# A change to a kernel

A Trainium2 kernel in Tile. Each change is traced through the code before it is run; then its result is given, and at the end why.

## The inputs

From the reference program:

~~~python
D_MODEL = 1024
BATCH = 1
SEQ = 512
DEPTH = 1
EPS = 1e-6
D_FF = 2816
MLA_HEADS = 8
MLA_Q_RANK = 384
MLA_KV_RANK = 256
MLA_NOPE = 64
MLA_ROPE = 32
MLA_V = 64
MLA_THETA = 10000.0
MLA_WIDTH = MLA_HEADS * MLA_V
DIL_HEADS = 8
DIL_HEAD_DIM = 64
DIL_PATTERNS = ((128, 1), (512, 4), (2048, 16))
DIL_WIDTH = DIL_HEADS * DIL_HEAD_DIM
ROPE_THETA = 500000.0
ROPE_DIM = DIL_HEAD_DIM // 4
N_BRANCH = 2
Q_BLOCK = 128
NEG = -1e30
IN_SPLITS = (MLA_Q_RANK, MLA_KV_RANK, MLA_ROPE, DIL_WIDTH, DIL_WIDTH, DIL_WIDTH, N_BRANCH * D_MODEL)
IN_DIM = int(sum(IN_SPLITS))
DEPTH_2 = 2
CHUNK = 64
N_MIXERS = 2
N_LAYERS_A = (DEPTH_2 + N_MIXERS - 1) // N_MIXERS
N_LAYERS_B = DEPTH_2 // N_MIXERS
CONV_A_WIDTH = 31
CONV_B_WIDTH = 3
N_GROUPS = 4
EXPERTS_PER_GROUP = 8
N_EXPERTS = N_GROUPS * EXPERTS_PER_GROUP
TOP_K = 2
D_EXPERT = D_MODEL // 2
ROUTE_BLOCK = 128
ALPHA = (2.0 * DEPTH_2) ** 0.25
BETA = (8.0 * DEPTH_2) ** -0.25
LN_EPS = 1e-5
_drawn_inputs = setup_inputs
def setup_inputs(seed=0):
    out = dict(first_inputs(seed))
    for name, value in second_inputs(seed + 1).items():
        if name != "x":
            out[name + "_2"] = value
    return out
def setup_inputs(seed=0):
    import zlib
    import numpy as np
    out = dict(_drawn_inputs(seed))
    spreads = {}
    factors = {'a_b_in_2': 8.0,
     'a_b_dw_2': 8.0,
     'a_ln_g_2': 8.0,
     'a_ln_b_2': 8.0,
     'a_b_out_2': 4.026,
     'ffn_ln_g_2': 2.944,
     'ffn_ln_b_2': 3.198,
     'r_b_group_2': 4.534,
     'r_b_expert_2': 5.727}
    for name, (base, spread) in spreads.items():
        noise = np.random.default_rng([zlib.crc32(name.encode()), seed]).standard_normal(out[name].shape)
        drawn = base * np.exp(spread * noise) if base else spread * noise
        out[name] = __import__('jax').numpy.asarray(drawn.astype(out[name].dtype))
    for name, factor in factors.items():
        out[name] = (out[name] * factor).astype(out[name].dtype)
    return out
~~~

## The kernel

This version passes the check below. Parts that the changes do not touch are left out, as marked.

~~~python
import math
from contextlib import ExitStack
import numpy as np
import concourse.bass as bass
import concourse.tile as tile
from concourse import mybir
from concourse.bass import ds
from concourse._compat import with_exitstack
F32 = mybir.dt.float32
F32R = mybir.dt.float32r
BF = mybir.dt.bfloat16
I32 = mybir.dt.int32
# ... lines 13 to 16 left out
P = 128
T = 512
D = 1024
DC = 8
DFF = 2816
EPS = 1e-6
# ... lines 23 to 25 left out
NSLAB = 22
# ... lines 27 to 42 left out
def layout(inp):
    r = {}
    def tiles(w, order=None, width=256):
# ... lines 46 to 75 left out
    for l in range(2):
        r[f"ada{l}"] = tiles(inp["ada_w_2"][l])
    r["a_in"], r["a_out"] = tiles(inp["a_w_in_2"][0]), tiles(inp["a_w_out_2"][0])
    r["b_in"], r["b_out"] = tiles(inp["b_w_in_2"][0]), tiles(inp["b_w_out_2"][0])
# ... lines 80 to 87 stand in the diff
    c = {}
    ident = np.eye(P, dtype=f)
    tri = np.triu(np.ones((P, P), f), 1)
    rot = np.zeros((P, P), f)
# ... lines 92 to 99 left out
    tabs = []
# ... lines 101 to 116 left out
    for r in range(P):
# ... lines 118 to 123 left out
        else:
            v[r] = (0, 0, 0, 1)
# ... lines 126 to 136 stand in the diff
    rows = np.zeros((3, T), f)
    rows[0] = j
    rows[2, :128] = (j[:128] // 64) * T + j[:128] % 64
    rows[1, :32] = np.arange(32)
    rows[1, 32:64] = np.arange(32) * T
    rows[1, 64:68] = np.arange(4)
# ... lines 143 to 149 stand in the diff
        self.n = nslab
    def job(self, fn, alloc=(), free=(), blocks=(), pieces=(), splits=None):
        self.jobs.append(dict(fn=fn, alloc=list(alloc), free=list(free), blocks=list(blocks), pieces=list(pieces)))
        return len(self.jobs) - 1
# ... lines 154 to 157 left out
        for j, job in enumerate(self.jobs):
# ... lines 159 to 164 left out
        for nme, b in born.items():
            for t in range(b, J):
                use[t] += 1
        for job in self.jobs:
# ... lines 169 to 171 left out
        for j, job in enumerate(self.jobs):
# ... lines 173 to 204 left out
def body(ctx, tc, A, out, stop=99, dbg=None):
    nc = tc.nc
    vec, act, pe, pool, sp = nc.vector, nc.scalar, nc.tensor, nc.gpsimd, nc.sync
    drv = Drv(NSLAB)
# ... lines 209 to 215 stand in the diff
    uid = [0]
    def nm(s):
        uid[0] += 1
        return f"{s}_{uid[0]}"
    def w_(dt=F32, shape=(P, T)):
        return wk.tile(list(shape), dt, name=nm("w"), tag="w")
    def s_(n=16, dt=F32):
        return sm.tile([P, n], dt, name=nm("s"), tag="s")
    def mm_():
        return mmp.tile([P, T], F32, name=nm("mm"), tag="mm")
    def ax_():
        return axp.tile([P, T], F32, name=nm("ax"), tag="ax")
# ... lines 228 to 230 left out
        S[name] = slab.tile(list(shape), dt, name=nm(name), tag="slab")
# ... lines 232 to 239 left out
        t = slab.tile([P, 2, b["kc"], P], F32R, name=nm("hl"), tag="slab")
# ... lines 241 to 247 left out
    def piece(name, src, kc, ncols=256):
        return dict(name=name, src=src, n=kc * ncols, pat="p (k n) -> p k n", dim=dict(k=kc))
    def blk(p, kc, c0, fn=None):
# ... lines 251 to 253 left out
        for job in drv.jobs:
# ... lines 255 to 263 left out
    def gemm(blocks, xh, xl, psums):
        kc = blocks[0]["kc"]
        for k in range(kc):
            for b, ps in zip(blocks, psums):
                h, l = xh(k), xl(k)
                pe.matmul(ps, b["hi"][:, k, :], h, start=(k == 0), stop=False)
                pe.matmul(ps, b["hi"][:, k, :], l, start=False, stop=False)
# ... lines 271 to 285 stand in the diff
    cact = cp.tile([P, 8], F32, name="cact")
    hpost = cp.tile([P, 16], F32, name="hpost")
    lncol = cp.tile([P, 3, 4, 8], F32, name="lncol")
# ... lines 289 to 294 left out
    def mod_cols():
        flush()
        vec.tensor_tensor(gb, mods1[:, 0, 16:24], cols[:, VOFF["a_b_out_2"] : VOFF["a_b_out_2"] + 8], ALU.mult)
        for i, (g, b, l, lm, base) in enumerate(LNS):
            gc = cols[:, VOFF[g] + 8 * l : VOFF[g] + 8 * l + 8]
            bc = cols[:, VOFF[b] + 8 * l : VOFF[b] + 8 * l + 8]
            sc, sh = mods1[:, lm, base + 8 : base + 16], mods[:, lm, base : base + 8]
            vec.tensor_tensor(lncol[:, i, 0, :], gc, sc, ALU.mult)
            vec.tensor_tensor(lncol[:, i, 1, :], bc, sc, ALU.mult)
# ... lines 304 to 311 stand in the diff
            pe.matmul(ps[:, t : t + 1], ssum[:, t * P : (t + 1) * P], onesf[:, 0:1], start=True, stop=True)
        return ps[:, 0:4]
    def bcast(c4):
        pb = ax_()
        for t in range(4):
            pe.transpose(pb[:, t * P : (t + 1) * P], c4[:, t : t + 1].to_broadcast([P, P]), ident)
        r = w_()
        act.activation(r, pb, AF.Copy)
        return r
    def rstd_cols(ssum, n, eps):
        ps = token_cols(ssum)
# ... lines 323 to 329 left out
    class Sum:
        def __init__(self, eng=None):
            self.t = None
            self.eng = eng or vec
        def add(self, x):
            if self.t is None:
                self.t = x
            else:
                n = w_()
                self.eng.tensor_tensor(n, self.t, x, op=ALU.add)
                self.t = n
# ... lines 341 to 344 left out
    def H(c):
        return S[f"h{c // 4}"][:, c % 4, :]
# ... lines 347 to 350 left out
    SH4 = (P, 4, T)
    XAL = [(f"{a}{i}", SH4, F32R) for a in ("xh", "xl") for i in (0, 1)]
    XFR = [a[0] for a in XAL]
    def prep_rms(c, g, sq):
        x = H(c)
        act.activation(XH(c), x, AF.Copy, scale=g)
        vec.scalar_tensor_tensor(XL(c), x, g, f32(XH(c)), op0=ALU.mult, op1=ALU.subtract)
# ... lines 358 to 364 left out
    st = {}
    def start():
        act.dma_start(cols, A["cols"])
        xv = A["xT"].rearrange("(c p) t -> p c t", p=P)
# ... lines 369 to 376 left out
    drv.job(start, alloc=[("h0", SH4, F32), ("h1", SH4, F32)])
    late_ = []
    def flush():
        todo = late_[:]
        late_.clear()
        for f in todo:
            f()
# ... lines 384 to 402 left out
        act.dma_start(t, bass.AP(tensor=pos.tensor, offset=pos.offset, ap=[[0, P], [1, T]]))
# ... lines 404 to 418 left out
        vec.tensor_scalar(kk, kk, M, M, op0=ALU.add, op1=ALU.subtract)
        for cc in (C1, C2, C3):
            vec.scalar_tensor_tensor(a, kk, -cc, a, op0=ALU.mult, op1=ALU.add)
        vec.tensor_scalar(a, a, tabc(i, 1), PI_LO, op0=ALU.add, op1=ALU.min)
# ... lines 423 to 532 left out
        drv.job(fn, alloc=list(alloc), free=[f"{tag}f0", f"{tag}f1"] + list(frees))
# ... lines 534 to 542 left out
    def dump(name):
        if dbg and name in dbg:
            def fn():
                for c in range(DC):
                    sp.dma_start(dbg[name][c * P : (c + 1) * P, :], H(c))
            drv.job(fn)
# ... lines 549 to 560 left out
    drv.job(first_prep, alloc=XAL)
# ... lines 562 to 572 left out
    def tblk(arr, j, kc=DC, width=256):
# ... lines 574 to 576 left out
    def gjob(bl, xh, xl, evac, alloc=(), free=()):
# ... lines 578 to 583 left out
        drv.job(fn, alloc=alloc, free=free, blocks=bl)
    def proj(js, evac, alloc=(), free=()):
        gjob([tblk("w_in", j) for j in js], XH, XL, evac, alloc, free)
    def to_tok(src, dst, j):
        pt = ax_()
# ... lines 589 to 593 left out
        vec.tensor_tensor(t, ps, st["R"], ALU.mult)
# ... lines 595 to 621 left out
            vec.tensor_tensor(t, S["tab"][:, 1 + i, :], st["R"], ALU.mult)
# ... lines 623 to 632 left out
            vec.scalar_tensor_tensor(q0, ps, sc, st["R"], op0=ALU.mult, op1=ALU.mult)
# ... lines 634 to 645 left out
            vec.tensor_tensor(t, ps, st["R"], ALU.mult)
# ... lines 647 to 675 left out
             lambda i, ps, h0=h0: vec.tensor_tensor(Qt(h0 + i), ps, S["tab"][:, i % 2, :], ALU.mult),
# ... lines 677 to 704 left out
        for kc in range(4):
# ... lines 706 to 713 left out
        vn, on = ("vd", "ob") if i < 8 else ("va", "oa")
        j = (i % 8) // 2
        po = mm_()
        for kc in range(4):
# ... lines 718 to 725 left out
    drv.job(ld_mask, alloc=[("mask", SH4, F32)])
# ... lines 727 to 753 left out
        drv.job(fn, alloc=al, free=fr)
    dump2("oah", "oah")
    dump2("obh", "obh")
    YAL = [(f"{a}{i}", SH4, F32R) for a in ("yh", "yl") for i in (0, 1)]
    YFR = [a[0] for a in YAL]
# ... lines 759 to 766 left out
        def ev_g(i, ps, c=c):
            t = w_()
            vec.tensor_tensor(t, ps, st["R"], ALU.mult)
# ... lines 770 to 783 left out
        drv.job(fn1, blocks=bl, free=["oah", "oal", "obh", "obl"] if c == 7 else [])
    def simple_out(arr, xh, xl, evac, frees, alloc):
        for a, b in ((0, 4), (4, 6), (6, 8)):
            gjob([tblk(arr, j) for j in range(a, b)], xh, xl, lambda i, ps, a=a: evac(a + i, ps),
                 alloc=alloc if a == 0 else [], free=frees if b == 8 else [])
# ... lines 789 to 794 left out
    simple_out("w_out", YH, YL, ev_mix, YFR, [("mf0", SH4, F32), ("mf1", SH4, F32)])
    post_rms("m", lambda c: col("mix_post_g", c), rms_next("ffn2_pre_g"), alloc=XAL)
    dump("h2")
# ... lines 798 to 803 stand in the diff
        drv.job(side, pieces=pc, alloc=al)
    drv.job(mod_cols)
# ... lines 806 to 809 left out
    dump("h3")
    if stop <= 3:
# ... lines 812 to 832 stand in the diff
            vec.tensor_tensor(m, v[:, 0:4], v[:, 0:4], ALU.mult)
            vec.tensor_tensor(m, v[:, 4:8], m, ALU.subtract)
# ... lines 835 to 843 stand in the diff
            (pool if c % 2 else vec).tensor_tensor(z, z, self.N, op=ALU.add)
            return z
    def CV(c):
        return S[f"cv{c // 4}"][:, c % 4, :]
    def conv_a():
# ... lines 849 to 856 left out
        drv.job(zero, alloc=[(n, (P, w), F32) for n, w in (("ua0", 1564), ("ub0", 1620), ("ua1", 1564), ("ub1", 1620))])
# ... lines 858 to 861 left out
        def conv(c):
# ... lines 863 to 875 left out
                    vec.tensor_tensor(o, o, st["ln"].sh, ALU.subtract)
# ... lines 877 to 879 left out
                vec.scalar_tensor_tensor(o, ps, b, st["ln"].sh, op0=ALU.add, op1=ALU.subtract)
                st["ln"].add(o)
        for c in range(DC + 1):
            bl = [tblk("a_in", c), tblk("a_in", 8 + c)] if c < DC else []
            def fn(c=c, bl=bl):
                if c < DC:
# ... lines 886 to 893 stand in the diff
                    act.activation(sg, ps[1], AF.Sigmoid, bias=col("a_b_in_2", 8 + c))
                    vec.scalar_tensor_tensor(u, ps[0], col("a_b_in_2", c), sg, op0=ALU.add, op1=ALU.mult)
                    taps(c)
                    for g in range(4):
                        for k in range(4):
# ... lines 899 to 901 left out
                            if (4 * g + k) % 8 < 5:
# ... lines 903 to 934 stand in the diff
            def fn(c=c, bl=bl):
                ps = [mm_() for _ in bl]
# ... lines 937 to 944 left out
                for j in (1, 2):
                    vec.scalar_tensor_tensor(o, up[:, j : j + T], col("b_w_dw_2", 8 * j + c), o, op0=ALU.mult, op1=ALU.add)
                vec.tensor_tensor(o, ps[0], o, ALU.mult)
                to_y(c, o)
# ... lines 949 to 999 stand in the diff
        W1 = wkA[:, 0:128].rearrange("p (t n) -> p t n", t=4)
# ... lines 1001 to 1003 left out
        gm, gs, gi = s_(4), s_(4), s_(4)
        vec.tensor_reduce(gm, G, axis=AX.X, op=ALU.max)
# ... lines 1006 to 1011 left out
        vec.tensor_reduce(gs, W4b, axis=AX.X, op=ALU.add)
        vec.tensor_scalar(w4, w4, 0.0, BIGI, op0=ALU.is_lt, op1=ALU.mult)
# ... lines 1014 to 1016 left out
        vec.tensor_reduce(gi, W4, axis=AX.X, op=ALU.min)
        vec.tensor_tensor(W4, i4, b3(gi, 4), ALU.not_equal)
        vec.tensor_scalar(w4, w4, NEG, None, op0=ALU.mult)
        W4x = w4.rearrange("p (t n o) -> p t n o", t=4, o=1).to_broadcast([P, 4, 4, 8])
        vec.tensor_tensor(W1.rearrange("p t (g e) -> p t g e", g=4), E.rearrange("p t (g e) -> p t g e", g=4), W4x, ALU.add)
        m1, m2, e1 = s_(4), s_(4), s_(4)
# ... lines 1023 to 1038 left out
        vec.tensor_scalar(q, e, 1.0, None, op0=ALU.add)
# ... lines 1040 to 1070 left out
        vec.tensor_scalar(fi, fl, 64.0, None, op0=ALU.is_gt)
        rb["flag"] = fi
        for i in range(4):
            pb = ax_()
# ... lines 1075 to 1091 stand in the diff
        ix = s_(1, I32)
        j1 = w_()
        for i in range(2):
            vec.scalar_tensor_tensor(j1, rw[:, i, :], sc, tokr, op0=ALU.is_equal, op1=ALU.mult, accum_out=wc[:, i : i + 1])
        vec.tensor_tensor(ix, wc[:, 0:1], wc[:, 1:2], ALU.add)
        return ix
    def slot_weight(sc):
        rw = S["rowsl"]
        wc = s_(4)
        j1 = w_()
        for i in range(2):
            vec.scalar_tensor_tensor(j1, rw[:, i, :], sc, rw[:, 2 + i, :], op0=ALU.is_equal, op1=ALU.mult,
                                     accum_out=wc[:, i : i + 1])
        vec.tensor_tensor(wc[:, 2:3], wc[:, 0:1], wc[:, 1:2], ALU.add)
        return wc[:, 2:3]
    def slot_onehot(sc, pt):
        rw = S["rowsl"]
        vec.tensor_scalar(pt, rw[:, 0, :], sc, None, op0=ALU.is_equal)
        vec.scalar_tensor_tensor(pt, rw[:, 1, :], sc, f32(pt), op0=ALU.is_equal, op1=ALU.add)
# ... lines 1111 to 1126 stand in the diff
            for ps, w in ((pg, wts[0:2]), (pu, wts[2:4])):
                for s in range(2):
                    o = k * P + 64 * s
                    pe.matmul(ps[64 * s : 64 * s + 64, :], xe[:, 1, o : o + 64], w[s][:, k4, :],
                              start=(k == 0), stop=(k == DC - 1))
    def hidden_a(pg, pu):
# ... lines 1133 to 1140 stand in the diff
        for k in range(4):
            pe.transpose(pt[:, k * P : (k + 1) * P], hd[:, k * P : (k + 1) * P], ident)
        act.activation(ht, pt, AF.Copy)
    def down(half, ht, wts, pd):
        for k2 in range(2):
            k = 2 * half + k2
            for n in range(2):
                for s in range(2):
                    pe.matmul(pd[n][64 * s : 64 * s + 64, :], ht[:, k * P + 64 * s : k * P + 64 * s + 64],
                              wts[s][:, k2, n * T : (n + 1) * T], start=(k == 0), stop=(k == 3))
    def weigh(pd, wc, ye):
        for n in range(2):
            a = slice(n * T, (n + 1) * T)
            act.activation(ye[:, 0, a], pd[n], AF.Copy, scale=wc)
            vec.scalar_tensor_tensor(ye[:, 1, a], pd[n], wc, f32(ye[:, 0, a]), op0=ALU.mult, op1=ALU.subtract)
    def combine(l, ptile, ye, each=None):
        for c in range(DC):
            py = mm_()
            for i in range(2):
                pe.matmul(py, ye[:, i, c * P : (c + 1) * P], ptile, start=(i == 0), stop=(i == 1))
            vec.scalar_tensor_tensor(H(c), py, mod(l, 40 + c, True), H(c), op0=ALU.mult, op1=ALU.add)
            if each:
# ... lines 1163 to 1169 stand in the diff
        hidden_b(hidden_a(pg, pu), ht)
    def whole_b(l, sc, ye, wd, ht):
        wc = slot_weight(sc)
        pt = w_(F32R)
        slot_onehot(sc, pt)
        pd = [mm_(), mm_()]
        for h in range(2):
            down(h, ht, wd[h], pd)
        weigh(pd, wc, ye)
        combine(l, pt, ye)
    def moe(l, last):
        eg, eu, ed = A["e_w_gate_2"][l], A["e_w_up_2"][l], A["e_w_down_2"][l]
# ... lines 1182 to 1285 stand in the diff
            for i in range(MAXB):
                vec.tensor_scalar(tmp, cum, float(i), None, op0=ALU.is_le)
# ... lines 1288 to 1290 left out
            vec.tensor_scalar(eid, eid, 31.0, None, op0=ALU.min)
            it = rows[:, 128 : 128 + MAXB]
# ... lines 1293 to 1334 stand in the diff
                    o = w_()
                    act.activation(o, z, AF.Identity, bias=col("ffn_ln_b_2", 8 + c), scale=col("ffn_ln_g_2", 8 + c))
                    sp.dma_start(out[c * P : (c + 1) * P, :], o)
                else:
                    t = w_()
                    vec.tensor_scalar(t, z, lnc(1, 0, c), lnc(1, 1, c), op0=ALU.mult, op1=ALU.add)
                    act.activation(XH(c), t, AF.Copy)
# ... lines 1342 to 1357 stand in the diff
    "x", "positions", "ffn1_pre_g", "ffn1_post_g", "ffn1_w_gate", "ffn1_w_up", "ffn1_w_down", "mix_pre_g", "w_in",
    "b_gate", "q_norm_g", "w_uq", "kv_norm_g", "w_uk", "w_uv", "w_branch_a", "w_branch_b", "w_out", "mix_post_g",
# ... lines 1360 to 1365 left out
def kernel(**inputs):
# ... lines 1367 to 1371 left out
    vals.update(constants())
    for n, a in vals.items():
# ... lines 1374 to 1380 stand in the diff
~~~

## The check

Each version is built for the chip and then run in the instruction-level simulator with its race detector on. The run must end, and the outputs must be finite and agree with the reference within bounds. A version can fail by a data race, a semaphore race, a deadlock, NaN or inf, wrong values, a read of memory that it has not written, or a refusal by the build. The simulator fills memory that was never written with NaN and refuses most reads of bytes that still belong to an earlier tile. Tile gives a tile its slot at its first write; tiles of one tag take their slots in the order in which the code first writes them, while other ready work may be reordered; a deadlock over slots is found when the kernel is built.

## Change 1, to the kernel above

~~~diff
--- before.py
+++ after.py
@@ -80,8 +80,10 @@
     rw = np.concatenate([inp["r_w_group_2"], inp["r_w_expert_2"]], axis=2)
     r["rw"] = np.ascontiguousarray(rw.reshape(2, 8, P, 36).transpose(2, 0, 1, 3))
     r["rbias"] = np.ascontiguousarray(np.concatenate([inp["r_b_group_2"], inp["r_b_expert_2"]], axis=1))
-    for n in ("e_w_gate_2", "e_w_up_2", "e_w_down_2"):
-        r[n] = np.ascontiguousarray(inp[n])
+    for n, k in (("e_w_gate_2", 4), ("e_w_up_2", 4), ("e_w_down_2", 2)):
+        w = inp[n]
+        w = w.reshape(2, 32, 2, k, P, w.shape[3])
+        r[n] = np.ascontiguousarray(w.transpose(0, 1, 2, 4, 3, 5))
     return r
 def constants():
     f = np.float32
@@ -126,11 +128,12 @@
             w[r] = (0, 0, 0, 0)
     tabs += [t, u, v, w]
     eye = np.tile(np.eye(32, dtype=f), (4, 1))
-    c["cst"] = np.concatenate([ident, tri, rot] + tabs + [eye], axis=1).astype(f)
+    c["cst"] = np.concatenate([ident, rot] + tabs + [eye], axis=1).astype(f)
     q = np.arange(T)[:, None]
     k = np.arange(T)[None, :]
     dd = np.abs(q - k)
     cnt = (dd <= 64).astype(int) + ((dd % 4 == 0) & (dd <= 256)) + ((dd % 16 == 0) & (dd <= 1024))
+    c["tri"] = tri
     mask = np.where(cnt > 0, np.log(np.maximum(cnt, 1).astype(np.float64)), NEG).astype(f)
     c["msk"] = mask
     j = np.arange(T)
@@ -143,7 +146,7 @@
     rows[1, 128:256] = np.arange(128)
     c["rws"] = rows
     return c
-CST_W = 3 * P + 24 + 32
+CST_W = 2 * P + 24 + 32
 class Drv:
     def __init__(self, nslab):
         self.jobs = []
@@ -209,7 +212,7 @@
     S = {}
     cp = ctx.enter_context(tc.tile_pool(name="cp", bufs=1))
     slab = ctx.enter_context(tc.tile_pool(name="slab", bufs=NSLAB))
-    wk = ctx.enter_context(tc.tile_pool(name="wk", bufs=8))
+    wk = ctx.enter_context(tc.tile_pool(name="wk", bufs=9))
     sm = ctx.enter_context(tc.tile_pool(name="sm", bufs=16))
     mmp = ctx.enter_context(tc.tile_pool(name="mmp", bufs=6, space=PSUM))
     axp = ctx.enter_context(tc.tile_pool(name="axp", bufs=2, space=PSUM))
@@ -271,15 +274,14 @@
                 pe.matmul(ps, b["lo"][:, k, :], h, start=False, stop=(k == kc - 1))
     cst = cp.tile([P, CST_W], F32, name="cst")
     ident = cst[:, 0:P]
-    tri = cst[:, P : 2 * P]
-    rotm = cst[:, 2 * P : 3 * P]
+    rotm = cst[:, P : 2 * P]
     def tabc(i, j):
-        o = 3 * P + 4 * i + j
+        o = 2 * P + 4 * i + j
         return cst[:, o : o + 1]
     onesf = cp.tile([P, P], F32, name="onesf")
     mhalf = cp.tile([P, 4], F32, name="mhalf")
     cols = cp.tile([P, NCOL], F32, name="cols")
-    eye32 = cst[:, 3 * P + 24 : 3 * P + 56]
+    eye32 = cst[:, 2 * P + 24 : 2 * P + 56]
     mods = cp.tile([P, 2, 48], F32, name="mods")
     mods1 = cp.tile([P, 2, 48], F32, name="mods1")
     gb = cp.tile([P, 8], F32, name="gb")
@@ -304,8 +306,46 @@
             vec.tensor_tensor(lncol[:, i, 1, :], lncol[:, i, 1, :], sh, ALU.add)
             vec.tensor_scalar(lncol[:, i, 2, :], gc, ALPHA, None, op0=ALU.mult)
             vec.tensor_scalar(lncol[:, i, 3, :], bc, ALPHA, None, op0=ALU.mult)
+        for l in range(2):
+            gs, bs = lncol[:, 2 * l, 0, :], lncol[:, 2 * l, 1, :]
+            t = w_()[:, 0:288].rearrange("p (k n) -> p k n", k=DC)
+            ps = ax_()
+            for c in range(DC):
+                vec.tensor_scalar(t[:, c, :], rwt[:, l, c, :], bs[:, c : c + 1], None, op0=ALU.mult)
+                vec.tensor_scalar(rwt[:, l, c, :], rwt[:, l, c, :], gs[:, c : c + 1], None, op0=ALU.mult)
+            for c in range(DC):
+                pe.matmul(ps[:, 0:36], onesf, t[:, c, :], start=(c == 0), stop=(c == DC - 1))
+            for c in range(DC):
+                pe.matmul(ps[:, 64:100], onesf, rwt[:, l, c, :], start=(c == 0), stop=(c == DC - 1))
+            vec.tensor_tensor(rbt[:, l, :], ps[:, 0:36], rbt[:, l, :], ALU.add)
+            vec.tensor_copy(rut[:, l, :], ps[:, 64:100])
     def lnc(i, k, c):
         return lncol[:, i, k, c : c + 1]
+    rwt = cp.tile([P, 2, DC, 36], F32, name="rwt")
+    rbt = cp.tile([P, 2, 36], F32, name="rbt")
+    rut = cp.tile([P, 2, 36], F32, name="rut")
+    rows = cp.tile([P, 256], F32, name="rows")
+    tokr = cp.tile([P, T], F32, name="tokr")
+    pcol = cp.tile([P, 32], F32, name="pcol")
+    trib = cp.tile([P, P], BF, name="trib")
+    onesb = cp.tile([P, P], BF, name="onesb")
+    def moe_consts():
+        act.dma_start(rwt, A["rw"])
+        rbs = A["rbias"]
+        act.dma_start(rbt, bass.AP(tensor=rbs.tensor, offset=rbs.offset, ap=[[0, P], [36, 2], [1, 36]]))
+        rw = A["rws"]
+        act.dma_start(rows, bass.AP(tensor=rw.tensor, offset=rw.offset + T, ap=[[0, P], [1, 256]]))
+        act.dma_start(tokr, bass.AP(tensor=rw.tensor, offset=rw.offset, ap=[[0, P], [1, T]]))
+        rows2, tri = w_()[:, 0:P], w_()[:, 0:P]
+        act.dma_start(tri, A["tri"])
+        act.dma_start(rows2, bass.AP(tensor=rw.tensor, offset=rw.offset + 2 * T, ap=[[0, P], [1, P]]))
+        vec.tensor_copy(trib, tri)
+        vec.memset(onesb, 1.0)
+        pt = ax_()
+        pe.transpose(pt[:, 0:P], rows2, ident)
+        vec.tensor_copy(pcol[:, 0:1], pt[:, 0:1])
+        pe.transpose(pt[:, P : 2 * P], rows[:, 128:256], ident)
+        vec.tensor_copy(pcol[:, 1:2], pt[:, P : P + 1])
     def token_cols(ssum):
         ps = ax_()
         for t in range(4):
@@ -798,6 +838,7 @@
     if stop <= 2:
         run()
         return
+    drv.job(moe_consts)
     ffn("r", A["ffn2_g"], A["ffn2_u"], A["ffn2_d"])
     while sides:
         pc, side, al = take_side()
@@ -812,21 +853,32 @@
         run()
         return
     class Stat:
-        def __init__(self):
-            self.s, self.q = Sum(pool), Sum()
+        def __init__(self, on_pe=False):
+            self.on_pe = on_pe
+            self.s, self.q = Sum(pool), Sum(pool if on_pe else vec)
+            self.ps = ax_() if on_pe else None
+            self.n = 0
         def shift(self, y0):
             pb = ax_()
             pe.matmul(pb, onesf, y0, start=True, stop=True)
             self.sh = w_()
             act.activation(self.sh, pb, AF.Copy, scale=1.0 / P)
         def add(self, y):
-            self.s.add(y)
+            if self.on_pe:
+                for t in range(4):
+                    pe.matmul(self.ps[:, t : t + 1], y[:, t * P : (t + 1) * P], onesf[:, 0:1],
+                              start=(self.n == 0 and t == 0), stop=(self.n == DC - 1), skip_group_check=True)
+            else:
+                self.s.add(y)
             self.q.add(square(y))
+            self.n += 1
         def end(self):
-            ps = ax_()
+            ps = self.ps or ax_()
             for i, x in enumerate((self.s.t, self.q.t)):
-                for t in range(4):
-                    pe.matmul(ps[:, 4 * i + t : 4 * i + t + 1], x[:, t * P : (t + 1) * P], onesf[:, 0:1], start=True, stop=True)
+                if x is not None:
+                    for t in range(4):
+                        pe.matmul(ps[:, 4 * i + t : 4 * i + t + 1], x[:, t * P : (t + 1) * P], onesf[:, 0:1],
+                                  start=(not self.on_pe and i == 0 and t == 0), stop=True, skip_group_check=True)
             v = s_(8)
             vec.tensor_scalar(v, ps[:, 0:8], 1.0 / D, None, op0=ALU.mult)
             m = s_(4)
@@ -835,9 +887,11 @@
             vec.tensor_scalar(m, m, 0.0, LN_EPS, op0=ALU.max, op1=ALU.add)
             r = s_(8)
             pool.tensor_tensor(r[:, 0:4], m, mhalf, op=ALU.pow)
-            self.R = bcast(r[:, 0:4])
             vec.scalar_tensor_tensor(r[:, 4:8], v[:, 0:4], -1.0, r[:, 0:4], op0=ALU.mult, op1=ALU.mult)
-            self.N = bcast(r[:, 4:8])
+            self.r = r
+        def rows(self):
+            self.R = bcast(self.r[:, 0:4])
+            self.N = bcast(self.r[:, 4:8])
         def apply(self, c, y):
             z = w_()
             vec.tensor_tensor(z, y, self.R, ALU.mult)
@@ -886,8 +940,6 @@
                     ps = [mm_() for _ in bl]
                     gemm(bl, XH, XL, ps)
                 flush()
-                if c:
-                    conv(c - 1)
                 if c < DC:
                     s = c % 2
                     sg, u = w_(), w_()
@@ -903,32 +955,73 @@
                                 vec.tensor_copy(d, x)
                             else:
                                 act.activation(d, x, AF.Copy)
+                if c:
+                    conv(c - 1)
+                if c < DC:
                     vec.tensor_scalar(H(c), H(c), ALPHA, gb[:, c : c + 1], op0=ALU.mult, op1=ALU.add)
             drv.job(fn, blocks=bl, alloc=[("cv0", SH4, F32), ("cv1", SH4, F32)] if c == 0 else [],
                     free=XFR if c == 7 else (["ua0", "ub0", "ua1", "ub1"] if c == 8 else []))
         def ln():
             L = st["ln"]
             L.end()
+            L.rows()
             for c in range(DC):
                 z = L.apply(c, CV(c))
                 act.activation(z, z, AF.Silu, bias=col("a_ln_b_2", c), scale=col("a_ln_g_2", c))
                 to_y(c, z)
         drv.job(ln, alloc=YAL, free=["cv0", "cv1"])
+    NAT = [(f"nat{i}", (P, 2, D), F32) for i in range(2)]
     def ev_res(l):
+        def nat(t):
+            return S[f"nat{t // 2}"][:, t % 2, :]
+        def turn_rows(hf):
+            for t in range(4):
+                pt = mm_()
+                for c in range(4):
+                    pe.transpose(pt[:, c * P : (c + 1) * P], H(4 * hf + c)[:, t * P : (t + 1) * P], ident)
+                if hf:
+                    st[f"nt{t}"] = pt
+                else:
+                    act.activation(nat(t)[:, 0:T], pt, AF.Copy)
+        def router(c):
+            for t in range(4):
+                pe.matmul(st["pl"][:, t * 36 : (t + 1) * 36], H(c)[:, t * P : (t + 1) * P], rwt[:, l, c, :],
+                          start=(c == 0 and t == 0), stop=(c == DC - 1), skip_group_check=True)
         def ev(c, ps):
             vec.scalar_tensor_tensor(H(c), ps, mod(l, 16 + c, True), H(c), op0=ALU.mult, op1=ALU.add)
             if c == 0:
-                st["ln"] = Stat()
+                L = st["ln"] = Stat()
                 def first():
-                    st["ln"].shift(H(0))
+                    L.shift(H(0))
                     for k in range(DC):
-                        vec.tensor_tensor(H(k), H(k), st["ln"].sh, ALU.subtract)
+                        vec.tensor_tensor(H(k), H(k), L.sh, ALU.subtract)
                     for k in range(4):
-                        st["ln"].add(H(k))
+                        L.add(H(k))
+                    def second():
+                        st["pl"] = ax_()
+                        for k in range(4):
+                            router(k)
+                        turn_rows(0)
+                    late_.append(second)
                 late_.append(first)
             elif c >= 4:
                 st["ln"].add(H(c))
+                if c == 5:
+                    late_.append(lambda: [router(4), router(5)])
+                if c == 7:
+                    flush()
+                    router(6)
+                    router(7)
+                    turn_rows(1)
         return ev
+    def rows_out(l):
+        r = st["ln"].r
+        for t in range(4):
+            sc, b = r[:, t : t + 1], r[:, 4 + t : 5 + t]
+            nt = S[f"nat{t // 2}"][:, t % 2, :]
+            act.activation(nt[:, 0:T], nt[:, 0:T], AF.Identity, bias=b, scale=sc)
+            act.activation(nt[:, T:D], st[f"nt{t}"], AF.Identity, bias=b, scale=sc)
+            act.dma_start(hrow[l][t * P : (t + 1) * P, :], nt)
     def conv_b():
         for c in range(DC):
             bl = [tblk("b_in", 8 * i + c) for i in range(3)]
@@ -949,51 +1042,24 @@
             al = YAL + [("up_", SH4, F32), ("up2_", SH4, F32)] if c == 0 else []
             drv.job(fn, blocks=bl, alloc=al, free=(XFR + ["up_", "up2_"]) if c == 7 else [])
     HNAT = (P, 2, D)
-    def HF(c):
-        return S[f"hf{c // 4}"][:, c % 4, :]
-    rwt = cp.tile([P, 2, DC, 36], F32, name="rwt")
-    rbt = cp.tile([P, 2, 36], F32, name="rbt")
-    rows = cp.tile([P, 256], F32, name="rows")
-    tokr = cp.tile([P, T], F32, name="tokr")
-    rows2 = cp.tile([P, P], F32, name="rows2")
-    pcol = cp.tile([P, 32], F32, name="pcol")
-    trib = cp.tile([P, P], BF, name="trib")
-    onesb = cp.tile([P, P], BF, name="onesb")
-    def moe_consts():
-        act.dma_start(rwt, A["rw"])
-        rbs = A["rbias"]
-        act.dma_start(rbt, bass.AP(tensor=rbs.tensor, offset=rbs.offset, ap=[[0, P], [36, 2], [1, 36]]))
-        rw = A["rws"]
-        act.dma_start(rows, bass.AP(tensor=rw.tensor, offset=rw.offset + T, ap=[[0, P], [1, 256]]))
-        act.dma_start(tokr, bass.AP(tensor=rw.tensor, offset=rw.offset, ap=[[0, P], [1, T]]))
-        act.dma_start(rows2, bass.AP(tensor=rw.tensor, offset=rw.offset + 2 * T, ap=[[0, P], [1, P]]))
-        vec.tensor_copy(trib, tri)
-        vec.memset(onesb, 1.0)
-        pt = ax_()
-        pe.transpose(pt[:, 0:P], rows2, ident)
-        vec.tensor_copy(pcol[:, 0:1], pt[:, 0:1])
-        pe.transpose(pt[:, P : 2 * P], rows[:, 128:256], ident)
-        vec.tensor_copy(pcol[:, 1:2], pt[:, P : P + 1])
     iota32 = rows[:, 0:32]
     iotaE = rows[:, 32:64]
     iota4 = rows[:, 64:68]
     rb = {}
     dp = ctx.enter_context(tc.tile_pool(name="dp", bufs=1, space=bass.MemoryType.DRAM))
     hrow = [dp.tile([T, D], F32, name=f"hrow{l}") for l in range(2)]
-    def logits(l):
-        pl = ax_()
-        for k in range(DC):
-            for t in range(4):
-                pe.matmul(pl[:, t * 36 : (t + 1) * 36], HF(k)[:, t * P : (t + 1) * P], rwt[:, l, k, :],
-                          start=(k == 0 and t == 0), stop=(k == DC - 1), skip_group_check=True)
-        return pl
     def route(l, pl):
         def b3(ap, n):
             return ap.rearrange("p (t o) -> p t o", o=1).to_broadcast([P, 4, n])
         lg = w_()
         L = lg[:, 0:144].rearrange("p (t n) -> p t n", t=4)
-        vec.tensor_tensor(L, pl[:, 0:144].rearrange("p (t n) -> p t n", t=4),
-                          rbt[:, l : l + 1, :].to_broadcast([P, 4, 36]), ALU.add)
+        r = st["ln"].r
+        lg2 = w_()
+        L2 = lg2[:, 0:144].rearrange("p (t n) -> p t n", t=4)
+        vec.tensor_tensor(L, pl[:, 0:144].rearrange("p (t n) -> p t n", t=4), b3(r[:, 0:4], 36), ALU.mult)
+        vec.tensor_tensor(L2, rut[:, l : l + 1, :].to_broadcast([P, 4, 36]), b3(r[:, 4:8], 36), ALU.mult)
+        vec.tensor_tensor(L2, L2, rbt[:, l : l + 1, :].to_broadcast([P, 4, 36]), ALU.add)
+        vec.tensor_tensor(L, L, L2, ALU.add)
         G = L[:, :, 0:4]
         E = L[:, :, 4:36]
         wkA = w_()
@@ -1075,17 +1141,6 @@
             for t in range(4):
                 pe.transpose(pb[:, t * P : (t + 1) * P], cw[:, 4 * i + t : 4 * i + t + 1].to_broadcast([P, P]), ident)
             act.activation(S["rowsl"][:, i, :], pb, AF.Copy)
-    def to_nat(l):
-        for t in range(4):
-            nt = S[f"nat{t // 2}"][:, t % 2, :]
-            for hf in range(2):
-                pt = mm_()
-                for c in range(4):
-                    pe.transpose(pt[:, c * P : (c + 1) * P], HF(4 * hf + c)[:, t * P : (t + 1) * P], ident)
-                dst = nt.rearrange("q (k p) -> q p k", k=DC)[:, hf * 64 : hf * 64 + 64, :]
-                src = pt.rearrange("q (p k) -> q p k", k=DC)
-                act.activation(dst, src, AF.Copy)
-            act.dma_start(hrow[l][t * P : (t + 1) * P, :], nt)
     def slot_index(sc):
         rw = S["rowsl"]
         wc = s_(4)
@@ -1111,16 +1166,19 @@
     def fetch(l, ix, xx):
         pool.indirect_dma_start(out=xx[:, 0, :], out_offset=None, in_=hrow[l][:, :],
                                 in_offset=bass.IndirectOffsetOnAxis(ap=ix[:, :1], axis=0))
-    def to_xe(xx):
+    def to_xe(l, xx):
         for h in range(2):
             pt = ax_()
             for k in range(4):
                 o = (4 * h + k) * P
                 pe.transpose(pt[:, k * P : (k + 1) * P], xx[:, 0, o : o + P], ident)
-            if h:
-                vec.tensor_copy(xx[:, 1, h * T : (h + 1) * T], pt)
-            else:
-                act.activation(xx[:, 1, h * T : (h + 1) * T], pt, AF.Copy)
+            for k in range(4):
+                c = 4 * h + k
+                o, i = xx[:, 1, c * P : (c + 1) * P], pt[:, k * P : (k + 1) * P]
+                if h:
+                    vec.tensor_scalar(o, i, lnc(2 * l, 0, c), lnc(2 * l, 1, c), op0=ALU.mult, op1=ALU.add)
+                else:
+                    act.activation(o, i, AF.Identity, bias=lnc(2 * l, 1, c), scale=lnc(2 * l, 0, c))
     def gate_up(half, xe, wts, pg, pu):
         for k4 in range(4):
             k = 4 * half + k4
@@ -1133,8 +1191,7 @@
         s = w_()
         act.activation(s, pg, AF.Silu)
         hd = w_()
-        vec.tensor_tensor(hd.rearrange("q (k p) -> q p k", k=4), pu.rearrange("q (p k) -> q p k", k=4),
-                          s.rearrange("q (p k) -> q p k", k=4), ALU.mult)
+        vec.tensor_tensor(hd, pu, s, ALU.mult)
         return hd
     def hidden_b(hd, ht):
         pt = ax_()
@@ -1163,7 +1220,7 @@
                 each(c)
     def whole_a(l, sc, xx, wg, wu, ht):
         fetch(l, slot_index(sc), xx)
-        to_xe(xx)
+        to_xe(l, xx)
         pg, pu = mm_(), mm_()
         for h in range(2):
             gate_up(h, xx, wg[h] + wu[h], pg, pu)
@@ -1182,104 +1239,63 @@
         def epiece(nme, src, kc):
             return dict(name=nme, src=src, n=2048, pat="p (k n) -> p k n", dim=dict(k=kc))
         def pieces(e):
-            g = eg[e].rearrange("(p k) n -> p k n", k=8)
-            u = eu[e].rearrange("(p k) n -> p k n", k=8)
-            d = ed[e].rearrange("(p k) n -> p k n", k=4)
-            return ([epiece(f"g{l}_{e}_{h}", g[:, 4 * h : 4 * h + 4, :], 4) for h in range(2)],
-                    [epiece(f"u{l}_{e}_{h}", u[:, 4 * h : 4 * h + 4, :], 4) for h in range(2)],
-                    [epiece(f"d{l}_{e}_{h}", d[:, 2 * h : 2 * h + 2, :], 2) for h in range(2)])
+            return ([epiece(f"g{l}_{e}_{h}", eg[e][h], 4) for h in range(2)],
+                    [epiece(f"u{l}_{e}_{h}", eu[e][h], 4) for h in range(2)],
+                    [epiece(f"d{l}_{e}_{h}", ed[e][h], 2) for h in range(2)])
         def prep():
-            L = st["ln"]
-            i = 2 * l
-            L.end()
-            zs = []
+            st["ln"].end()
+            rows_out(l)
+            route(l, st["pl"])
+        def residual():
+            L, i = st["ln"], 2 * l
+            L.rows()
             for c in range(DC):
                 z = L.apply(c, H(c))
-                act.activation(HF(c), z, AF.Identity, bias=lnc(i, 1, c), scale=lnc(i, 0, c))
-                vec.tensor_scalar(H(c), z, lnc(i, 2, c), lnc(i, 3, c), op0=ALU.mult, op1=ALU.add)
-            pl = logits(l)
-            to_nat(l)
-            route(l, pl)
+                act.activation(H(c), z, AF.Identity, bias=lnc(i, 3, c), scale=lnc(i, 2, c))
         NPAIR = 16
         ET = mybir.EngineType
         ENG = (ET.PE, ET.Activation, ET.DVE, ET.Pool)
-        drv.job(prep, alloc=[("hf0", SH4, F32), ("hf1", SH4, F32), ("rowsl", SH4, F32), ("nat0", HNAT, F32), ("nat1", HNAT, F32)],
-                free=["hf0", "hf1", "nat0", "nat1"])
-        dump(f"xm{l}")
+        drv.job(prep, alloc=[("rowsl", SH4, F32)], free=["nat0", "nat1"])
         XX = [(f"xx{l}_{i}", HNAT, F32) for i in range(2)]
+        XV = [(f"xv{l}", HNAT, F32)]
         YE = [(f"ye{l}_{i}", HNAT, F32R) for i in range(2)]
         cur = [dict() for _ in range(NPAIR)]
         ex = [(pieces(2 * p), pieces(2 * p + 1)) for p in range(NPAIR)]
+        def more(c, engines=ENG[:3]):
+            for arm in tc.Switch({e: c["v"] for e in engines}, 2):
+                if arm == 1:
+                    yield
         def ahead(p):
             if p >= NPAIR:
                 return
-            sc = s_(1)
-            vec.tensor_scalar(sc, pcol[:, 0:1], float(2 * p * T), None, op0=ALU.add)
-            cur[p]["sc"] = sc
-            fetch(l, slot_index(sc), S[f"xx{l}_{p % 2}"])
+            c = cur[p]
+            c["sc"], c["sc2"] = s_(1), s_(1)
+            vec.tensor_scalar(c["sc"], pcol[:, 0:1], float(2 * p * T), None, op0=ALU.add)
+            vec.tensor_scalar(c["sc2"], pcol[:, 0:1], float(2 * p * T + 64), None, op0=ALU.add)
+            fetch(l, slot_index(c["sc"]), S[f"xx{l}_{p % 2}"])
+        def ahead2(p):
+            if p >= NPAIR:
+                return
+            c = cur[p]
+            c["v"] = nc.values_load(rb["flag"][0:1, p : p + 1], engines=ENG, min_val=0, max_val=1)
+            for _ in more(c, (ET.DVE, ET.Pool)):
+                fetch(l, slot_index(c["sc2"]), S[f"xv{l}"])
         def begin():
             ahead(0)
             ahead(1)
-            to_xe(S[f"xx{l}_0"])
-        drv.job(begin, alloc=XX + YE)
-        for p in range(NPAIR):
-            pA, pB = ex[p]
-            c = cur[p]
-            def f0(p=p, pA=pA, pB=pB, c=c):
-                c["pg"], c["pu"] = mm_(), mm_()
-                gate_up(0, S[f"xx{l}_{p % 2}"], [pA[0][0]["t"], pB[0][0]["t"], pA[1][0]["t"], pB[1][0]["t"]], c["pg"], c["pu"])
-                c["wc"] = slot_weight(c["sc"])
-                c["v"] = nc.values_load(rb["flag"][0:1, p : p + 1], engines=ENG, min_val=0, max_val=1)
-            def f1(p=p, pA=pA, pB=pB, c=c):
-                gate_up(1, S[f"xx{l}_{p % 2}"], [pA[0][1]["t"], pB[0][1]["t"], pA[1][1]["t"], pB[1][1]["t"]], c["pg"], c["pu"])
-                hd = hidden_a(c["pg"], c["pu"])
-                if p:
-                    q = cur[p - 1]
-                    combine(l, q["pt"], S[f"ye{l}_{(p - 1) % 2}"])
-                c["ht"] = w_()
-                hidden_b(hd, c["ht"])
-                c["pt"] = w_(F32R)
-                slot_onehot(c["sc"], c["pt"])
-            def m1(p=p, pA=pA, pB=pB, c=c):
-                c["ht2"] = w_()
-                c["sc2"] = s_(1)
-                vec.tensor_scalar(c["sc2"], c["sc"], 64.0, None, op0=ALU.add)
-                for arm in tc.Switch({e: c["v"] for e in ENG}, 2):
-                    if arm == 1:
-                        whole_a(l, c["sc2"], S[f"xx{l}_{p % 2}"],
-                                [[pA[0][h]["t"], pB[0][h]["t"]] for h in range(2)],
-                                [[pA[1][h]["t"], pB[1][h]["t"]] for h in range(2)], c["ht2"])
-                ahead(p + 2)
-            def f2(p=p, pA=pA, pB=pB, c=c):
-                c["pd"] = [mm_(), mm_()]
-                down(0, c["ht"], [pA[2][0]["t"], pB[2][0]["t"]], c["pd"])
-                if p + 1 < NPAIR:
-                    to_xe(S[f"xx{l}_{(p + 1) % 2}"])
-            def f3(p=p, pA=pA, pB=pB, c=c):
-                down(1, c["ht"], [pA[2][1]["t"], pB[2][1]["t"]], c["pd"])
-                weigh(c["pd"], c["wc"], S[f"ye{l}_{p % 2}"])
-            def m2(p=p, pA=pA, pB=pB, c=c):
-                for arm in tc.Switch({e: c["v"] for e in ENG[:3]}, 2):
-                    if arm == 1:
-                        whole_b(l, c["sc2"], S[f"ye{l}_{(p + 1) % 2}"],
-                                [[pA[2][h]["t"], pB[2][h]["t"]] for h in range(2)], c["ht2"])
-            drv.job(f0, pieces=[pA[0][0], pB[0][0], pA[1][0], pB[1][0]])
-            drv.job(f1, pieces=[pA[0][1], pB[0][1], pA[1][1], pB[1][1]])
-            drv.job(m1, pieces=[x for e in (pA, pB) for y in e[:2] for x in y])
-            drv.job(f2, pieces=[pA[2][0], pB[2][0]])
-            drv.job(f3, pieces=[pA[2][1], pB[2][1]])
-            drv.job(m2, pieces=[x for e in (pA, pB) for x in e[2]])
-        def rest():
+            ahead2(0)
+            to_xe(l, S[f"xx{l}_0"])
+        MAXB = 8
+        tab = {}
+        def rest_table():
             cnt = rb["cnt"]
-            nb = s_(32)
+            eid, base, cum, nb = s_(MAXB), s_(MAXB), s_(32), s_(32)
+            eidi, nbi = s_(MAXB, I32), s_(1, I32)
+            tab.update(eidi=eidi, nbi=nbi, base=base)
             vec.tensor_scalar(nb, cnt, 128.0, None, op0=ALU.is_gt)
             for i in range(2, 4):
                 vec.scalar_tensor_tensor(nb, cnt, 128.0 * i, nb, op0=ALU.is_gt, op1=ALU.add)
-            cum = s_(32)
             vec.tensor_tensor_scan(cum, onesf[:, 0:32], nb, 0.0, op0=ALU.mult, op1=ALU.add)
-            MAXB = 8
-            eid = s_(MAXB)
-            base = s_(MAXB)
             tmp = s_(32)
             exs = s_(32)
             vec.tensor_tensor(exs, cum, nb, ALU.subtract)
@@ -1293,42 +1309,91 @@
             vec.tensor_tensor(base, it, base, ALU.subtract)
             vec.tensor_scalar(base, base, 128.0, 128.0, op0=ALU.mult, op1=ALU.add)
             vec.scalar_tensor_tensor(base, eid, 512.0, base, op0=ALU.mult, op1=ALU.add)
-            eidi = s_(MAXB, I32)
             vec.tensor_copy(eidi, eid)
-            nbi = s_(1, I32)
             vec.tensor_copy(nbi, cum[:, 31:32])
-            nblk = nc.values_load(nbi[0:1, 0:1], min_val=0, max_val=MAXB)
+        def rest():
+            nblk = nc.values_load(tab["nbi"][0:1, 0:1], min_val=0, max_val=MAXB)
             with tc.For_i(0, nblk) as i:
-                e = sp.value_load(eidi[0:1, ds(i, 1)], min_val=0, max_val=31)
+                e = sp.value_load(tab["eidi"][0:1, ds(i, 1)], min_val=0, max_val=31)
                 wt = {}
-                for nme, src, kc, tot in (("g", eg, 4, 8), ("u", eu, 4, 8), ("d", ed, 2, 4)):
+                for nme, src, kc in (("g", eg, 4), ("u", eu, 4), ("d", ed, 2)):
                     for h in range(2):
                         t = slab.tile([P, 2048], F32, name=nm("lw"), tag="slab")
                         v = t.rearrange("p (k n) -> p k n", k=kc)
-                        s4 = src[ds(e, 1)].rearrange("a (p k) n -> p (a k) n", k=tot)
-                        sp.dma_start(v, s4[:, kc * h : kc * h + kc, :])
+                        sp.dma_start(v, src[ds(e, 1)].rearrange("a h p k n -> h p (a k) n")[h])
                         wt[nme, h] = v
                 bs = s_(1)
-                vec.tensor_copy(bs, base[:, ds(i, 1)])
+                vec.tensor_copy(bs, tab["base"][:, ds(i, 1)])
                 sc = s_(1)
                 vec.tensor_tensor(sc, pcol[:, 1:2], bs, ALU.add)
                 ht = w_()
                 whole_a(l, sc, S[f"xx{l}_0"], [[wt["g", h]] * 2 for h in range(2)], [[wt["u", h]] * 2 for h in range(2)], ht)
                 whole_b(l, sc, S[f"ye{l}_0"], [[wt["d", h]] * 2 for h in range(2)], ht)
         LW = [(f"lw{l}{i}_", (P, 2048), F32) for i in range(6)]
-        drv.job(rest, alloc=LW, free=[a[0] for a in LW] + ["rowsl"] + [a[0] for a in XX])
+        drv.job(begin, alloc=XX + XV + YE)
+        drv.job(residual)
+        dump(f"xm{l}")
+        for p in range(NPAIR):
+            pA, pB = ex[p]
+            c = cur[p]
+            def gu_w(h, pA=pA, pB=pB):
+                return [pA[0][h]["t"], pB[0][h]["t"], pA[1][h]["t"], pB[1][h]["t"]]
+            def f0(p=p, c=c, gu_w=gu_w):
+                c["pg"], c["pu"] = mm_(), mm_()
+                gate_up(0, S[f"xx{l}_{p % 2}"], gu_w(0), c["pg"], c["pu"])
+                c["pg2"], c["pu2"] = mm_(), mm_()
+                for _ in more(c):
+                    to_xe(l, S[f"xv{l}"])
+                    gate_up(0, S[f"xv{l}"], gu_w(0), c["pg2"], c["pu2"])
+                c["wc"] = slot_weight(c["sc"])
+            def f1(p=p, c=c, gu_w=gu_w):
+                gate_up(1, S[f"xx{l}_{p % 2}"], gu_w(1), c["pg"], c["pu"])
+                hd = hidden_a(c["pg"], c["pu"])
+                c["ht2"] = w_()
+                for _ in more(c):
+                    gate_up(1, S[f"xv{l}"], gu_w(1), c["pg2"], c["pu2"])
+                    hidden_b(hidden_a(c["pg2"], c["pu2"]), c["ht2"])
+                if p:
+                    combine(l, cur[p - 1]["pt"], S[f"ye{l}_{(p - 1) % 2}"])
+                c["ht"] = w_()
+                hidden_b(hd, c["ht"])
+                c["pt"] = w_(F32R)
+                slot_onehot(c["sc"], c["pt"])
+                ahead(p + 2)
+                ahead2(p + 1)
+            def f2(p=p, pA=pA, pB=pB, c=c):
+                c["pd"] = [mm_(), mm_()]
+                down(0, c["ht"], [pA[2][0]["t"], pB[2][0]["t"]], c["pd"])
+                if p + 1 < NPAIR:
+                    to_xe(l, S[f"xx{l}_{(p + 1) % 2}"])
+            def f3(p=p, pA=pA, pB=pB, c=c):
+                down(1, c["ht"], [pA[2][1]["t"], pB[2][1]["t"]], c["pd"])
+                weigh(c["pd"], c["wc"], S[f"ye{l}_{p % 2}"])
+            def m2(p=p, pA=pA, pB=pB, c=c):
+                for _ in more(c):
+                    whole_b(l, c["sc2"], S[f"ye{l}_{(p + 1) % 2}"], [[pA[2][h]["t"], pB[2][h]["t"]] for h in range(2)], c["ht2"])
+            drv.job(f0, pieces=[pA[0][0], pB[0][0], pA[1][0], pB[1][0]])
+            drv.job(f1, pieces=[pA[0][1], pB[0][1], pA[1][1], pB[1][1]])
+            if p == 1:
+                drv.job(lambda: rest_table())
+            if p == NPAIR - 1:
+                drv.job(lambda: rest(), alloc=LW, free=[a[0] for a in LW])
+            drv.job(f2, pieces=[pA[2][0], pB[2][0]])
+            drv.job(f3, pieces=[pA[2][1], pB[2][1]])
+            drv.job(m2, pieces=[x for e in (pA, pB) for x in e[2]])
         def tail():
-            L = st["ln"] = Stat()
+            L = st["ln"] = Stat(True)
             def each(c):
                 if c == 0:
                     L.shift(H(0))
                 vec.tensor_tensor(H(c), H(c), L.sh, ALU.subtract)
                 L.add(H(c))
             combine(l, cur[NPAIR - 1]["pt"], S[f"ye{l}_{(NPAIR - 1) % 2}"], each)
-        drv.job(tail, free=[a[0] for a in YE])
+        drv.job(tail, free=["rowsl"] + [a[0] for a in XX + XV + YE])
         def ffn_ln():
             L = st["ln"]
             L.end()
+            L.rows()
             for c in range(DC):
                 z = L.apply(c, H(c))
                 if last:
@@ -1342,16 +1407,15 @@
                     vec.tensor_tensor(XL(c), t, f32(XH(c)), ALU.subtract)
                     act.activation(H(c), z, AF.Identity, bias=lnc(1, 3, c), scale=lnc(1, 2, c))
         drv.job(ffn_ln, alloc=[] if last else XAL)
-    drv.job(moe_consts)
     conv_a()
-    simple_out("a_out", YH, YL, ev_res(0), YFR, [])
+    simple_out("a_out", YH, YL, ev_res(0), YFR, NAT)
     moe(0, False)
     dump("x0")
     if stop <= 5:
         run()
         return
     conv_b()
-    simple_out("b_out", YH, YL, ev_res(1), YFR, [])
+    simple_out("b_out", YH, YL, ev_res(1), YFR, NAT)
     moe(1, True)
     run()
 _INS = [
@@ -1374,7 +1438,7 @@
         arrays[f"in_{n}_dram"] = a
         aps[n] = nc.dram_tensor(f"in_{n}_dram", a.shape, mybir.dt.from_np(a.dtype), kind="ExternalInput").ap()
     out = nc.dram_tensor("out_0_dram", _SHAPE, F32, kind="ExternalOutput").ap()
-    with tile.TileContext(nc) as tc:
+    with tile.TileContext(nc, schedule_with_timeline_sim=True) as tc:
         body(tc, aps, out)
     r = run_bass_kernel_spmd(nc, [arrays], core_ids=[0])
     return np.ascontiguousarray(r.results[0]["out_0_dram"].T)[None]
~~~

### Trace

1. The diff in order.
 - `layout`: expert weights become `[2,32,2,P,k,n]`.
 - `constants`: `tri` leaves `cst` (`CST_W` 440 to 312) and becomes its own input.
 - `wk` goes from 8 to 9 slots.
 - `mod_cols` folds the LayerNorm gain and shift into `rwt`/`rbt` and fills the new `rut`.
 - `moe_consts` moves before `ffn("r", ...)`; `rows2` and `tri` become `w` tiles.
 - `Stat` gains `on_pe` (sums in one `ax` bank) and `end` splits off `rows`.
 - `conv(c - 1)` moves behind `taps(c)`.
 - `ev_res` gains router matmuls (`ax`) and row transposes (`mm`, `nat`).
 - `rows_out` is new; `logits`, `to_nat` and `HF` go.
 - `to_xe` applies gain and shift; `hidden_a` loses its permutation.
 - The pair loop splits the second block over f0, f1 and m2, with slab `xv`; `rest` moves between f1 and f2 of pair 15.
 - The TileContext gets a scheduling option.

2. Weight layout. Does the new order match the activations? Gate row = h*512 + k*128 + p, stored `[h][p][k]`. `to_xe` transposes columns `o = (4*h+k)*P`, so partition p of chunk c is feature 128c+p, and `gate_up` uses `k = 4*half + k4`. Down: 512 = 2*2*128, chunk `k = 2*half + k2`; `hidden_b` transposes columns k*128 onward, and `hidden_a` now keeps natural column order. All three agree. In `rest`, `"a h p k n -> h p (a k) n"` merges a of size 1, leaving `[P,kc,n]` for `v`. Matched.

3. Folded router. The target is sum((H*R+N)*g+b)*w + bias. `t` takes w*bs before `rwt` is multiplied by gs; the ones-matmul over `t` added to `rbt` gives the constant, and the one over the new `rwt` gives `rut`. `route` forms pl*R + rut*N + rbt. `r[:,4:8]` is -mean*R, that is N. The algebra holds. The second group (columns 64:100) starts with the first finished: the Trainium skill's PSUM page says a start clears bits, not data, so columns 0:36 survive. `moe_consts` runs as a job before `ffn("r")`, and `mod_cols` after, so `rwt` and `rbt` are loaded first. Indices 0 and 2 fit the three rows of `lncol`, which the loop above has filled.

4. `moe_consts`. Who supplies `A["tri"]`? `c["tri"] = tri` enters `vals`, for which `kernel` makes a dram tensor each. `tri` `[P,P]` fits the `w` slice. `pcol` columns 0 and 1 are written, and only those are read. `rotm`, `tabc` and `eye32` all move down by P, consistently with the concatenate order.

5. `Stat`. Non-PE `end`: only i=0, t=0 starts; the other seven columns find clear bits and overwrite. PE form: the first add (n=0, t=0) starts and clears the bank; columns 1..3 overwrite on c=0 and add for c=1..7. `end` skips `self.s.t` (None) and writes columns 4..7 without a start; their bits have been clear since that start, so each is overwritten. With two `ax` slots: `shift`'s `pb` and `self.ps`, then `bcast` through the other slot after `end`. `combine` uses `mm`, so `ps` is not disturbed.

6. `ev_res`, flush by flush. Job 0 (c=0..3) queues `first`. Job 1's flush subtracts the shift from all eight chunks, adds four, queues `second`; then ev(5) queues routers 4 and 5 behind it. Job 2's flush runs `second` (`pl`, routers 0..3, `turn_rows(0)`), then 4 and 5; ev(7) does 6, 7 and `turn_rows(1)`. The flush inside `gjob` is left out; the `conv_a` job shows gemm, flush, evacuation. Could chunks 6 and 7 miss the shift? Subtraction precedes their residual add and the sum is linear, so no. `pl` starts only at c=0, t=0, and no other matmul writes that bank until `route` reads it.

7. PSUM slots there. Does `turn_rows(1)` deadlock on six `mm` slots? Two gemm outputs plus four `nt` tiles make six; `rows_out` in `prep` reads them before any other `mm` request. `turn_rows(0)` evacuates each tile at once. `ax`: `pl` plus `end`'s `ps` make two; `ps` frees after `v`, and `route` reads `pl` before asking for `pb`. No cycle.

8. Row path. `nat` columns 0:512 are written by `turn_rows(0)`; 512:1024 come from PSUM through ACT, legal. `rows_out` stores H*R+N by token; gain and shift follow in `to_xe`, per partition. `residual` turns `H` into the scaled residual after the transposes and router have read it, and before the first `combine` (m2 of pair 0 under the flag, otherwise f1 of pair 1). `nat0/1` are allocated by the first `simple_out` job and freed at `prep`.

9. conv order. `s = c % 2`, so u(c) lands in the other buffer from conv(c-1); `H(c)` is scaled afterwards, as before. The interiors of `taps` and `conv` are left out; the printed part shows c passed explicitly.

10. Pair loop, `xv`. p=0: `begin` fetches `xv` under flag 0; f0 transposes `xv[:,0]` into `xv[:,1]`; f1 reads `[:,1]`, and only then `ahead2(1)` fetches into `xv[:,0]`. p=7 is the same. p=15: `ahead(17)` and `ahead2(16)` return. `pg2`, `pu2` and `ht2` are written and read under the same flag, so an untaken arm leaves no unwritten read. Engines: the fetch arm uses DVE and Pool only; the others use PE, ACT and DVE, as listed. The `xv` DMA is issued in one conditional and waited for in another; Tile makes those semaphores, and no manual wait is removed. The Trainium skill does not say more.

11. Slots in the loop. `mm`: pg, pu, pg2, pu2 are 4 of 6 through f0; pg and pu free before `combine`. `w` in f1: hd, old pt, s, hd2, ht2 are 5 of 9. `s` near `rest_table` (p=1): flag, cnt, wc, sc of pairs 2 and 3, sc2 of pairs 1..3 are at most 8; adding eid, base, cum, nb, tmp, exs gives 14, while eidi and nbi come after cnt and nb are last read. Within 16 on the printed lines.

12. `rest` at p=15, after f1. `xx_0` belonged to pair 14, done; `ye_0` was pair 14's, combined in f1(15); m2(15) reuses `ye_0` later, f3(15) uses `ye_1`. `rowsl`, `xx` and `xv` free at `tail`. Slabs: h 2, rowsl 1, xx 2, xv 1, ye 2, LW 6, up to 4 down pieces: 18 of 22.

13. Space. `wk` +2048 B, `rut` +288, `cst` -512, `rows2` -512: about +1.3 KiB. The total cannot be formed, since `NCOL` is left out; the 22 slabs, nine `w` and sixteen `s` take about 196 KiB of 208.

14. Weighing. No fault follows from the printed lines. The riskiest new access is `xv`, fetched in one conditional and read in another; the shared flag value, and the order of f0's `to_xe`, which reads `xv[:,0]`, before f1's `ahead2(p + 1)`, close it. What remains open is tight SBUF room and the builder's treatment of tiles crossing conditionals. The forecast is a pass.

Verdict before the run: it passes the check (chance of passing: 75 in 100).

### Result

The version passed the check.

## Why change 1 passed

A near version deadlocked:

~~~text
DeadlockException: Deadlock detected!
Tile w_2678_15624 (needed by I-15584, BassTileLoopBlock from kernel.py::1315) is waiting for a slot of tag 'w' of pool 'wk' (bufs=8); only 3 of that tag's slots are held (by w_2652_15500, w_2664_15560, w_2666_15567), but this control-flow block can't start until as many are free as its body uses.
If the tiles on a line above must be live at the same time, raise bufs= for their tag or give some of them another tag.
  line 1440, in kernel: with tile.TileContext(nc, schedule_with_timeline_sim=True) as tc:
~~~

From that version to this one (the hunks that bear on the fault; 5 others are left out):

~~~diff
--- before.py
+++ after.py
@@ -212,5 +213,5 @@
     cp = ctx.enter_context(tc.tile_pool(name="cp", bufs=1))
     slab = ctx.enter_context(tc.tile_pool(name="slab", bufs=NSLAB))
-    wk = ctx.enter_context(tc.tile_pool(name="wk", bufs=8))
+    wk = ctx.enter_context(tc.tile_pool(name="wk", bufs=9))
     sm = ctx.enter_context(tc.tile_pool(name="sm", bufs=16))
     mmp = ctx.enter_context(tc.tile_pool(name="mmp", bufs=6, space=PSUM))
~~~

The tightest place is the `w` pool around the dynamic loop in `rest`. `rest` now runs between f1 and f2 of pair 15, so f1's tiles outlive it: `c["ht"]` and `c["pt"]` are read later by `down` and `combine`, and `c["ht2"]` by m2. The near version's message names three held slots out of `bufs=8`, likely these three.

The rule comes from the message: the control-flow block "can't start until as many are free as its body uses". Three held of eight leave five free, and the loop, a `BassTileLoopBlock`, was refused; so its body needs more than five. The holders cannot free: their readers stand after the loop and write `mm` tiles, which the code first writes behind the loop's own `mm` tiles and which take their slots in that order.

The line that keeps it right is `wk = ctx.enter_context(tc.tile_pool(name="wk", bufs=9))`: with the same three held, six are free, and the build passed, so six suffice. The printed body asks for six `w` tiles: `ht`, the `j1` of `slot_index` and of `slot_weight`, `s` and `hd` of `hidden_a`, and `pt` of `whole_b`; three held plus six make nine. That the builder counts all six, though they are not all live at once, is inferred from the two builds.

The 5 other hunks are not printed; if they are the ones of change 1 that move `tri` out of `cst` and `rows2` out of `cp`, they give back 512 + 512 = 1024 bytes per partition against the 2048 of the ninth slot. That they were needed for room is likely; a build with only the ninth slot was not run.

On a chip. No chip run of this version is shown, and a pass in the simulator leaves that open.

The trace in hindsight. The forecast was right, but the deciding place was not reached. Step 11 counts `w` only in f1 ("5 of 9"), and step 12 checks slabs and buffers around `rest`, never the `w` slots held across the loop: three, plus the body's need. Step 13 notes the ninth slot merely as bytes. Step 11's `sm` list leaves out the short-lived `wc` and `ix` of `slot_index`, and its bound also rests on left-out lines of `rest_table` and `route`. Step 12's "18 of 22" recounts: 2+1+2+1+2+6+4 = 18. Step 13's sum recounts: the largest printed `s` tile is `s_(32)`, 128 bytes, and 22*8192 + 9*2048 + 16*128 bytes is 196 KiB.

Steps 6 and 9 rest partly on left-out lines. The pass settles the SBUF room and the tiles crossing conditionals for the build, and in the simulator for the arms that this run took.

To carry over. When a Tile loop or conditional block is moved between a tile's write and its last read, add the slots held across the block by tiles that its body does not use to all that its body uses of that tag, and compare with `bufs`.
